# A change to a kernel

A Trainium2 kernel in raw Bass. Each change is traced through the code before it is run; then its result is given, and at the end why.

## The inputs

From the reference program:

~~~python
D_MODEL = 2048
BATCH = 1
SEQ = 256
DEPTH = 2
EPS = 1e-6
N_EVEN = (DEPTH + 1) // 2
N_ODD = DEPTH // 2
D_A = D_MODEL // 2
POOL_WINDOWS = (2, 4, 8, 16)
N_POOL_GROUPS = len(POOL_WINDOWS)
G_A = D_A // N_POOL_GROUPS
D_B = D_MODEL // 2
H_B = 4
DH_B = D_B // H_B
CHUNK = 128
D_IN_AB = D_A + 2 * D_B
D_MIX_AB = D_A + D_B
D_C = D_MODEL
CONV_K = 31
D_FF = ((8 * D_MODEL // 3 + 255) // 256) * 256
kernel_name = "hybrid_pool_sgu_conformer_block"
_drawn_inputs = setup_inputs
def setup_inputs(seed: int = 0) -> dict:
    key = jax.random.key(seed)
    ks = jax.random.split(key, 32)
    f32 = jnp.float32
    nrm = lambda k, shape, scale: (jax.random.normal(k, shape, f32) * scale).astype(f32)
    gain = lambda k, shape: 1.0 + 0.05 * jax.random.normal(k, shape, f32)
    bias = lambda k, shape: 0.02 * jax.random.normal(k, shape, f32)
    NE, NO, L = N_EVEN, N_ODD, DEPTH
    return {
        "x": jax.random.normal(ks[0], (BATCH, SEQ, D_MODEL), f32),
        "ab_norm_pre": gain(ks[1], (NE, D_MODEL)),
        "ab_w_in": nrm(ks[2], (NE, D_MODEL, D_IN_AB), D_MODEL ** -0.5),
        "a_w_group": nrm(ks[3], (NE, N_POOL_GROUPS, G_A, G_A), G_A ** -0.5),
        "a_scale": 0.5 + 0.1 * jax.random.normal(ks[4], (NE, D_A), f32),
        "b_ln_g": gain(ks[5], (NE, D_B)),
        "b_ln_b": bias(ks[6], (NE, D_B)),
        "b_w_s": nrm(ks[7], (NE, H_B, CHUNK, CHUNK), CHUNK ** -0.5),
        "b_b_s": gain(ks[8], (NE, H_B, CHUNK)),
        "ab_w_out": nrm(ks[9], (NE, D_MIX_AB, D_MODEL), D_MIX_AB ** -0.5),
        "ab_norm_post": gain(ks[10], (NE, D_MODEL)),
        "c_norm_pre": gain(ks[11], (NO, D_MODEL)),
        "c_w_pw1": nrm(ks[12], (NO, D_MODEL, 2 * D_C), D_MODEL ** -0.5),
        "c_b_pw1": bias(ks[13], (NO, 2 * D_C)),
        "c_w_dw": nrm(ks[14], (NO, CONV_K, D_C), CONV_K ** -0.5),
        "c_b_dw": bias(ks[15], (NO, D_C)),
        "c_ln_g": gain(ks[16], (NO, D_C)),
        "c_ln_b": bias(ks[17], (NO, D_C)),
        "c_w_pw2": nrm(ks[18], (NO, D_C, D_MODEL), D_C ** -0.5),
        "c_b_pw2": bias(ks[19], (NO, D_MODEL)),
        "c_norm_post": gain(ks[20], (NO, D_MODEL)),
        "f_norm_pre": gain(ks[21], (L, D_MODEL)),
        "f_w_gate": nrm(ks[22], (L, D_MODEL, D_FF), D_MODEL ** -0.5),
        "f_w_up": nrm(ks[23], (L, D_MODEL, D_FF), D_MODEL ** -0.5),
        "f_w_down": nrm(ks[24], (L, D_FF, D_MODEL), D_FF ** -0.5),
        "f_norm_post": gain(ks[25], (L, D_MODEL)),
    }
def setup_inputs(seed=0):
    import zlib
    import numpy as np
    out = dict(_drawn_inputs(seed))
    spreads = {}
    factors = {'b_ln_b': 5.994, 'c_b_pw1': 4.765, 'c_ln_b': 5.033, 'c_b_pw2': 3.196}
    for name, (base, spread) in spreads.items():
        noise = np.random.default_rng([zlib.crc32(name.encode()), seed]).standard_normal(out[name].shape)
        drawn = base * np.exp(spread * noise) if base else spread * noise
        out[name] = __import__('jax').numpy.asarray(drawn.astype(out[name].dtype))
    for name, factor in factors.items():
        out[name] = (out[name] * factor).astype(out[name].dtype)
    return out
~~~

## The kernel

This version passes the check below. Parts that the changes do not touch are left out, as marked.

~~~python
from contextlib import ExitStack
import concourse.bass as bass
import numpy as np
from concourse import mybir
F32 = mybir.dt.float32
F32R = mybir.dt.float32r
ALU = mybir.AluOpType
ACT = mybir.ActivationFunctionType
AX = mybir.AxisListType
P = 128
D = 2048
SEQ = 256
T = SEQ // P
KT = D // P
DA = D // 2
# ... lines 16 to 24 left out
UNIT = 1024
BANK = 512
# ... lines 27 to 29 left out
LAST = CCH - 1
PE_WARM = 6
TURN_WARM = 14
PAIRED = 5
# ... lines 34 to 46 stand in the diff
Q_A = 4
Q_U = 8
Q_OUT = 12
# ... lines 50 to 59 left out
X_PARTS = [(0, 1), (1, 2), (2, 4), (4, 8), (8, 12), (12, 16)]
# ... lines 61 to 64 left out
V_ASCALE = 64
V_BA, V_BG, V_BDW, V_LNG, V_LNB = 72, 88, 104, 120, 136
V_ALL = 152
# ... lines 68 to 71 left out
def used_count(q, s):
    return q * 4 + (s + 1)
# ... lines 74 to 87 left out
    return 8 * (b - 1) + (4 * t + c if b % 2 == 0 else by_tile_halves(t, c)) + 1
def turned(b, t, c):
    return 8 * (b - 1) + (4 * t + c if b == 2 else by_tile_halves(t, c)) + 1
# ... lines 91 to 97 stand in the diff
    return CLOSED * layer + n
def closed_count(layer, n):
    return 4 * ((CLOSED - 1) * layer + n)
# ... lines 101 to 104 left out
def trunk(nc, d_x, d_xT, d_consts, d_units, d_vecs, d_taps, d_ident, d_bs, d_lng, d_lnb, d_bpw2, d_post, d_hid, d_out):
    with ExitStack() as ctx:
        sb = lambda name, shape, dt=F32: ctx.enter_context(nc.sbuf_tensor(name, shape, dt))
        row = lambda name, shape, dt=F32: ctx.enter_context(nc.sbuf_tensor(name, shape, dt, align_bytes=ROW))
        sem = lambda name: ctx.enter_context(nc.semaphore(name))
        vecs = sb("vecs", [P, V_ALL])
# ... lines 111 to 121 left out
        xT_hi = row("xT_hi", [P, KT, SEQ], F32R)
        xT_lo = row("xT_lo", [P, KT, SEQ], F32R)
        raw = row("raw", [P, 4, UNIT])
        w_hi = row("w_hi", [P, 4, UNIT], F32R)
        w_lo = row("w_lo", [P, 4, UNIT], F32R)
        gpost = row("gpost", [P, D])
        tok = row("tok", [P, D])
        junk = row("junk", [P, 2, BANK], mybir.dt.bfloat16)
        rs_diag = tok[:, 0:T * P].rearrange("p (t n) -> p t n", n=P)
        acc = ctx.enter_context(nc.psum_tensor("acc", [P, 8, BANK], F32))
        with ExitStack() as m:
            mrow = lambda name, shape, dt=F32: m.enter_context(nc.sbuf_tensor(name, shape, dt, align_bytes=ROW))
            xT_raw = mrow("xT_raw", [P, KT, SEQ])
            c_raw = mrow("c_raw", [P, 4, UNIT])
        with ExitStack() as m:
            mb = lambda name, shape, dt=F32: m.enter_context(nc.sbuf_tensor(name, shape, dt))
            mrow = lambda name, shape, dt=F32: m.enter_context(nc.sbuf_tensor(name, shape, dt, align_bytes=ROW))
# ... lines 139 to 151 left out
        with ExitStack() as m:
            mb = lambda name, shape, dt=F32: m.enter_context(nc.sbuf_tensor(name, shape, dt))
            mrow = lambda name, shape, dt=F32: m.enter_context(nc.sbuf_tensor(name, shape, dt, align_bytes=ROW))
# ... lines 155 to 171 left out
            crs = mb("crs", [P, T])
        with ExitStack() as m:
            mb = lambda name, shape, dt=F32: m.enter_context(nc.sbuf_tensor(name, shape, dt))
# ... lines 175 to 183 stand in the diff
            mrow("under_early_hidden_hi", [P, FT - 8, SEQ])
            parts = mrow("parts", [P, 4, BANK])
            mrow("under_early_hidden_lo", [P, FT - 8, SEQ])
            gate_sum_lo = mrow("gate_sum_lo", [P, 3 * BANK], F32R)
        with ExitStack() as m:
            mrow = lambda name, shape, dt=F32: m.enter_context(nc.sbuf_tensor(name, shape, dt, align_bytes=ROW))
            mrow("under_hidden", [P, 2 * FT, SEQ])
            down_raw_sum = mrow("down_raw_sum", [P, 3 * BANK])
            down_sum_lo = mrow("down_sum_lo", [P, 3 * BANK], F32R)
        with ExitStack() as m:
            mrow = lambda name, shape, dt=F32: m.enter_context(nc.sbuf_tensor(name, shape, dt, align_bytes=ROW))
            mrow("under_hidden_again", [P, 2 * FT, SEQ])
            last_parts = mrow("last_parts", [P, 4, BANK])
        gate_raw_sum = gpost[:, 0:3 * BANK]
        first_parts = tok[:].rearrange("p (n c) -> p n c", c=BANK)
# ... lines 199 to 225 left out
        units_used = sem("units_used")
# ... lines 227 to 246 left out
        dve_step = sem("dve_step")
# ... lines 248 to 277 left out
        raw_corner_ready = sem("raw_corner_ready")
        raw_sum_ready = sem("raw_sum_ready")
# ... lines 280 to 285 stand in the diff
        rows_lo_ready = sem("rows_lo_ready")
        first_kept = sem("first_kept")
        parts_ready = sem("parts_ready")
        closed = sem("closed")
        token0_paused = sem("token0_paused")
        folded = sem("folded")
# ... lines 292 to 323 left out
        def wait_sum(eng, t, ready0, count0, q):
            if t == 0:
                eng.wait_ge(ready0, count0)
            else:
                eng.wait_ge(units_used, used_count(q, 3))
        def wait_y(eng, e, j, t):
            wait_sum(eng, t, y0_ready, 2 * e + j + 1, Y_LAST[e][j])
        def private_bank(z, t, h):
# ... lines 332 to 337 stand in the diff
            return tok[:, t * DA:t * DA + BANK].rearrange("p (i k b) -> p k i b", k=4, b=32)
        def by_token(hT, i, t):
# ... lines 340 to 346 left out
        def _(sp):
            def load(q, s):
                sp.dma_start(raw[:, s, :], d_units[q * 4 + s]).then_inc(raw_landed[s], 16)
            def load_xT(n):
                k0, k1 = X_PARTS[n]
                sp.dma_start(xT_raw[:, k0:k1, :], d_xT[:, k0:k1, :]).then_inc(xT_landed[n], 16)
            def load_half(s, h):
                hs = slice(h * BANK, (h + 1) * BANK)
                sp.dma_start(raw[:, s, hs], d_units[s, :, hs]).then_inc(first_landed[2 * s + h], 16)
            load_xT(0)
            sp.dma_start(vecs[:], d_vecs).then_inc(vecs_landed, 16)
# ... lines 358 to 388 left out
            def fetch_hidden(i, layer):
                for t in range(T):
                    sp.wait_ge(hid_stored[t], i * 16 + (FFC * layer + 1) * 16)
                    src = d_hid[t].rearrange("(i a) (q n) -> q a i n", a=32, n=P)
                    for quadrant in range(4):
                        dst = tok[32 * quadrant:32 * (quadrant + 1), t * DA:t * DA + BANK].rearrange("p (i n) -> p i n", n=P)
# ... lines 395 to 433 left out
        def _(pool):
# ... lines 435 to 446 left out
            def split(q, s):
                pool.wait_ge(hi_ready, hi_count(q, s))
                nc.gpsimd.tensor_tensor(w_lo[:, s, :], raw[:, s, :], w_hi[:, s, :],
                                        ALU.subtract).then_inc(lo_ready_pool, 1)
# ... lines 451 to 496 left out
            def add_pair(p):
# ... lines 498 to 501 left out
                first = (conv[:, 0:2, :], sq[:, 0]) if p == 1 else (conv_sum[:], sq_sum[:])
# ... lines 503 to 521 left out
        def _(act):
# ... lines 523 to 527 left out
            def hi_xin(n):
                k0, k1 = X_PARTS[n]
                act.wait_ge(xT_landed[n], 16)
                nc.scalar.activation(xT_hi[:, k0:k1, :], xT_raw[:, k0:k1, :], ACT.Copy).then_inc(xin_hi_ready, 1)
            def split(q, s, gain=None):
                act.wait_ge(raw_landed[s], landings(q, s) * 16)
                if not (isinstance(q, int) and q == 0):
                    act.wait_ge(units_used, used_count(q - 1, s))
                scale = 1.0 if gain is None else vecs[:, gain:gain + 1]
                nc.scalar.activation(w_hi[:, s, :], raw[:, s, :], ACT.Copy, scale=scale).then_inc(hi_ready, 1)
# ... lines 538 to 543 left out
            def split_quad(q, gain=None, k0=0):
                for s in range(4):
                    split(q, s, None if gain is None else gain + k0 + s)
# ... lines 547 to 569 left out
            def hi_xT(b, par, t, cs, gain=None):
                for c in cs:
                    act.wait_ge(x_turned, turned(b, t, c))
                    src = pairs(turn_bank(b, par, t, c))
                    dst = xT_hi[:, 4 * c:4 * c + 4, t * P:(t + 1) * P]
                    if gain is None:
                        nc.scalar.activation(dst, src, ACT.Copy).then_inc(xT_hi_ready, 1)
                    else:
                        for n in range(4):
# ... lines 579 to 584 stand in the diff
                split(q, 0, gain)
                split(q, 1, gain + 1)
# ... lines 587 to 591 left out
                split_quad(q + 1, gain, 4)
# ... lines 593 to 595 left out
                hi_xT(b, par, 1, (2, 3), gain)
                split(q + 2, 2)
# ... lines 598 to 604 stand in the diff
            hi_xin(0)
            act.wait_ge(vecs_landed, 16)
# ... lines 607 to 650 left out
            for g in range(4):
                act.wait_ge(group_ready, g + 1)
                for n in range(2):
                    k = 2 * g + n
                    last = nc.scalar.activation(mix_hi[:, k, :], acc[:, 4 + g, n * SEQ:(n + 1) * SEQ], ACT.Copy,
                                                scale=vecs[:, V_ASCALE + k:V_ASCALE + k + 1])
# ... lines 657 to 662 left out
            for g in range(4):
                act.wait_ge(gated_ready, g + 1)
                nc.scalar.activation(mix_hi[:, 8 + 2 * g:10 + 2 * g, :], vm[:, g * BANK:(g + 1) * BANK].rearrange(
                    "p (k n) -> p k n", n=SEQ), ACT.Copy).then_inc(gb_hi_ready, 1)
                split(Q_OUT + 1, g)
            split_quad(Q_OUT + 2)
            split_quad(Q_OUT + 3)
            split_quad(Q_OUT + 4)
            square_y(0, 0, 0, (0, 1))
            square_y(0, 0, 1, (0, 1))
            for k in range(5, 8):
                split_quad(Q_OUT + k)
# ... lines 675 to 680 stand in the diff
                        src = parts[:, 2 * t, :]
                    else:
                        wait_sum(act, t, gu0_ready, i + (11 * layer + 1), i * 4 + (q0 + 3))
                        src = acc[:, private_bank(par, t, 0), :]
                    nc.scalar.activation(tok[:, t * DA + BANK:(t + 1) * DA], src, ACT.Silu,
                                         scale=x_rs[:, t:t + 1]).then_inc(silu_ready, 1)
# ... lines 687 to 693 stand in the diff
                    act.wait_ge(raw_sum_ready, n)
# ... lines 695 to 728 stand in the diff
                    for c in range(FFC):
                        q = qd + j * FFC + c
                        if c in FAST_DOWN[j]:
                            split_fast(q, down_sum(layer, j, c), down_raw_sum[:])
# ... lines 733 to 739 stand in the diff
                            split_quad(q)
                        if j == 0 and c == 0:
                            silu(FFC - 1, 0)
                            silu(FFC - 1, 1)
                        if j == 0 and c < len(SUM_BATCHES):
                            a0, a1 = SUM_BATCHES[c]
                            act.wait_ge(units_used, used_count(qd - 1, 3))
                            hi_rows(rows + c + 2, hs_hi[:, a0:a1, :],
# ... lines 748 to 756 left out
            def spread_rs(b, t):
                act.wait_ge(x_rs_ready, 2 * b + t + 1)
                nc.scalar.activation(rs_diag[:, t, :], ident[:], ACT.Copy, scale=x_rs[:, t:t + 1]).then_inc(rs_diag_ready, 1)
            def hi_xc(t, ks):
                for k in ks:
                    act.wait_ge(x_turned, turned(2, t, k // 4))
                    nc.scalar.activation(xT_hi[:, k, t * P:(t + 1) * P], pairs(turn_bank(2, 1, t, k // 4))[:, k % 4, :], ACT.Copy,
                                         scale=vecs[:, c_gain + k:c_gain + k + 1]).then_inc(xc_hi_ready, 1)
# ... lines 765 to 795 left out
            def begin_taps(n):
# ... lines 797 to 802 left out
                nc.scalar.activation(acc[:, chain_bank(n), SEQ:2 * SEQ], gated[:, n % RING, 1:1 + SEQ], ACT.Copy,
                                     scale=taps[:, n, 1:2]).then_inc(taps_begun, 1)
# ... lines 805 to 809 left out
            def tap_pair(n, p):
                for i in range(2):
                    j = SINGLE + 2 * p + i
                    if p == 0:
                        if n:
                            act.wait_ge(pair_added, (PAIRED - 1) * n)
                        dst = acc[:, 6, i * SEQ:(i + 1) * SEQ]
                    else:
                        if n:
                            act.wait_ge(pair_added, (PAIRED - 1) * (n - 1) + p)
                        dst = prod[:, 2 * (p - 1) + i, :]
# ... lines 821 to 846 left out
            for i in range(LAST_PE):
# ... lines 848 to 853 left out
                nc.scalar.activation(prod[:, i % slots, :], gated[:, LAST % RING, j:j + SEQ], ACT.Copy,
                                     scale=taps[:, LAST, j:j + 1]).then_inc(prod_ready, 1)
# ... lines 856 to 860 left out
            for k in range(KT):
                act.wait_ge(c_normed, k + 1)
                nc.scalar.activation(conv[:, k, :], conv[:, k, :], ACT.Silu, bias=vecs[:, V_LNB + k:V_LNB + k + 1],
                                     scale=vecs[:, V_LNG + k:V_LNG + k + 1]).then_inc(c_silu, 1)
# ... lines 865 to 883 left out
            nc.scalar.activation(first_parts[:, 2, :], first_parts[:, 2, :], ACT.Copy, scale=y_rs[:, 1:2]).then_inc(last_scaled, 1)
        @block.vector
        def _(dve):
            steps = [0]
            def after(ins):
# ... lines 889 to 894 stand in the diff
            def split_halves(s, gain):
                for h in range(2):
                    hs = slice(h * BANK, (h + 1) * BANK)
                    dve.wait_ge(first_hi_ready, 2 * s + h + 1)
                    nc.vector.scalar_tensor_tensor(w_lo[:, s, hs], raw[:, s, hs], vecs[:, gain:gain + 1], w_hi[:, s, hs],
                                                   ALU.mult, ALU.subtract).then_inc(first_lo_ready, 1)
            def lo_xin(n):
                k0, k1 = X_PARTS[n]
                dve.wait_ge(xin_hi_ready, n + 1)
                nc.vector.tensor_tensor(xT_lo[:, k0:k1, :], xT_raw[:, k0:k1, :], xT_hi[:, k0:k1, :],
                                        ALU.subtract).then_inc(xin_lo_ready, 1)
            def split(q, s, gain=None):
                dve.wait_ge(hi_ready, hi_count(q, s))
                if gain is None:
                    ins = nc.vector.tensor_tensor(w_lo[:, s, :], raw[:, s, :], w_hi[:, s, :], ALU.subtract)
                else:
                    ins = nc.vector.scalar_tensor_tensor(w_lo[:, s, :], raw[:, s, :], vecs[:, gain:gain + 1], w_hi[:, s, :],
                                                         ALU.mult, ALU.subtract)
                ins.then_inc(lo_ready, 1)
            def split_quad(q, gain=None, k0=0):
                for s in range(4):
                    split(q, s, None if gain is None else gain + k0 + s)
# ... lines 917 to 939 left out
            def lo_xT(b, par, t, cs, gain=None):
                for c in cs:
# ... lines 942 to 944 left out
                    dst = xT_lo[:, 4 * c:4 * c + 4, t * P:(t + 1) * P]
                    if gain is None:
                        nc.vector.tensor_tensor(dst, src, hi, ALU.subtract).then_inc(xT_lo_ready, 1)
# ... lines 948 to 953 left out
            def join_rows(raw_sum, hi, lo, n):
                r = raw_sum[:, 0:n * BANK].rearrange("p (a c) -> p a c", c=BANK)
                nc.vector.tensor_tensor(r, hi, lo, ALU.add).then_inc(rows_joined, 1)
            def sum_rows(raw_sum, n, count):
                r = raw_sum[:, 0:n * BANK].rearrange("p (a c) -> p a c", c=BANK)
                a11, a21, a12, a22 = [r[:, :, i * P:(i + 1) * P] for i in range(4)]
                dve.wait_ge(rows_joined, count)
                after(nc.vector.tensor_tensor(a22, a21, a22, ALU.subtract))
                after(nc.vector.tensor_tensor(a21, a11, a21, ALU.subtract))
                after(nc.vector.tensor_tensor(a11, a22, a11, ALU.subtract))
                nc.vector.tensor_tensor(a12, a11, a12, ALU.add).then_inc(rows_ready, 1)
            def lo_rows(n, dst, raw_sum, hi):
# ... lines 966 to 971 stand in the diff
                add_y(e, par, 0, (0, 1))
                split(q, 0, gain)
# ... lines 974 to 989 left out
                lo_xT(b, par, 0, (2, 3), gain)
                split(q + 2, 1)
# ... lines 992 to 1004 stand in the diff
            for s in range(HALVED):
                split_halves(s, ab + s)
# ... lines 1007 to 1010 left out
            split_quad(Q_V + 1, ab, 4)
# ... lines 1012 to 1098 left out
            for g in range(4):
                dve.wait_ge(gb_hi_ready, g + 1)
                nc.vector.tensor_tensor(mix_lo[:, 8 + 2 * g:10 + 2 * g, :], vm[:, g * BANK:(g + 1) * BANK].rearrange(
                    "p (k n) -> p k n", n=SEQ), mix_hi[:, 8 + 2 * g:10 + 2 * g, :], ALU.subtract).then_inc(gb_lo_ready, 1)
# ... lines 1103 to 1110 left out
            def ffn(layer, q0, gain, par, e):
                def hidden(i, t):
                    dve.wait_ge(silu_ready, i * 2 + (22 * layer + t + 1))
                    up = parts[:, 2 * t + 1, :] if i in FAST_CHUNKS else acc[:, private_bank(par, t, 1), :]
                    nc.vector.scalar_tensor_tensor(tok[:, t * DA:t * DA + BANK], up, x_rs[:, t:t + 1],
                                                   tok[:, t * DA + BANK:(t + 1) * DA], ALU.mult, ALU.mult).then_inc(hid_ready, 1)
                def turn_hidden(i, t):
                    dve.wait_ge(hid_ready, i * 2 + (22 * layer + t + 1))
                    nc.vector.transpose(tok[:, t * DA + BANK:(t + 1) * DA],
                                        tok[:, t * DA:t * DA + BANK]).then_inc(hid_turned[t], 1)
                def lo_hid(i, t):
# ... lines 1122 to 1138 stand in the diff
                def split_fast(q, n, raw_sum, sum_lo):
                    split(q, 0)
                    split(q, 1)
# ... lines 1142 to 1149 stand in the diff
                    after(nc.vector.tensor_tensor(dst[:, 2, :], q7, dst[:, 1, :], ALU.add))
                    nc.vector.tensor_tensor(dst[:, 1, :], q5, dst[:, 1, :], ALU.subtract)
                    nc.vector.tensor_tensor(dst[:, 3, :], q5, dst[:, 2, :], ALU.subtract).then_inc(parts_ready, 1)
                def close(kept, z, dst, t, h):
                    dve.wait_ge(parts_ready, kept + 1)
                    part = dst[:, 2 * t + h, :]
                    nc.vector.tensor_tensor(part, acc[:, private_bank(z, t, h), :], part, ALU.add).then_inc(closed, 1)
                def fold(z, t, h):
                    y = acc[:, private_bank(z, t, h), :]
                    nc.vector.tensor_tensor(y, y, last_parts[:, 2 * t + h, :], ALU.add).then_inc(folded, 1)
                rows = (1 + len(SUM_BATCHES)) * layer
# ... lines 1161 to 1214 stand in the diff
                    lo_rows(rows + n + 2, hs_lo[:, a0:a1, :],
                            down_raw_sum[:, 0:(a1 - a0) * BANK].rearrange("p (a c) -> p a c", c=BANK), hs_hi[:, a0:a1, :])
                for j in range(2):
                    z = par if j else 1 - par
# ... lines 1219 to 1225 stand in the diff
                            a0, a1 = SUM_BATCHES[c]
                            k = 4 * (FAST_DOWN[1][0] + a0)
# ... lines 1228 to 1230 left out
                            if c == 1:
                                turn_hidden(FFC - 1, 0)
# ... lines 1233 to 1235 left out
                            dve.wait_ge(rows_lo_ready, rows + c + 1)
                            join_rows(down_raw_sum[:], first_tiles(hT_hi, k, a1 - a0), first_tiles(hT_lo, k, a1 - a0), a1 - a0)
                            split(q, 1)
                            sum_rows(down_raw_sum[:], a1 - a0, rows + c + 2)
                            split(q, 2)
                            if c == 3:
                                lo_hid(FFC - 1, 0)
                                lo_hid(FFC - 1, 1)
                            split(q, 3)
# ... lines 1245 to 1251 stand in the diff
                                    fold(z, 1, h)
                                dve.wait_ge(token0_paused, layer + 1)
                                for h in range(2):
                                    fold(z, 0, h)
                            split(q, 2)
                            split(q, 3)
                        else:
                            split_quad(q)
# ... lines 1260 to 1264 left out
                        if j == 1 and c == 0:
                            for t in range(T):
                                wait_sum(dve, t, y0_ready, 2 * e + 1, qd + FFC - 1)
                                for h in range(2):
                                    close(closing(layer, CLOSED - 2), 1 - z, first_parts, t, h)
                        if j == 1 and c == 1:
                            gain_y(e, par, 0, (0, 1))
                            gain_y(e, par, 1, (0, 1))
# ... lines 1273 to 1279 stand in the diff
                for k in ks:
                    if k % 4 == 0:
                        dve.wait_ge(xc_hi_ready, conv_parted(t, k + 3))
                    ts = slice(t * P, (t + 1) * P)
                    nc.vector.scalar_tensor_tensor(xT_lo[:, k, ts], pairs(turn_bank(2, 1, t, k // 4))[:, k % 4, :],
                                                   vecs[:, c_gain + k:c_gain + k + 1], xT_hi[:, k, ts],
                                                   ALU.mult, ALU.subtract).then_inc(xc_lo_ready, 1)
# ... lines 1287 to 1427 left out
        def _(pe):
# ... lines 1429 to 1471 left out
            def turn_x(b, par, t, cs):
                for c in cs:
# ... lines 1474 to 1481 left out
                    for n in range(4):
                        k = 4 * c + n
                        src, dst = x[:, t, k * P:(k + 1) * P], pairs(turn_bank(b, par, t, c))[:, n, :]
# ... lines 1485 to 1606 left out
            def product(bank, a_hi, a_lo, b_hi, b_lo, start=False, stop=False, resumed=False):
                mm(acc[:, bank, :], a_hi, b_hi, start=start, stop=False, skip_group_check=resumed)
# ... lines 1609 to 1627 stand in the diff
                    wait_split(q, s)
                    for t in range(T):
                        last = unit_by_token(s, hi, lo, k0 + s, z, t, False, s == 3 and (stop is not None or pause == t),
                                             resumed=resumed)
                        if t == T - 1:
                            last.then_inc(units_used, 1)
                        elif stop is not None and s == 3:
                            last.then_inc(stop, 1)
            def ffn(layer, q0, b, y_par, par):
                pool = layer == 1
                open_ffn(q0, b, y_par, par, pool)
                x_quads(q0, b, y_par, par, gu0_ready, pool)
                rows = (1 + len(SUM_BATCHES)) * layer
# ... lines 1641 to 1649 stand in the diff
                    else:
                        pe.wait_ge(hid_ready, i * 2 + 22 * layer)
# ... lines 1652 to 1660 stand in the diff
                            quad(q + c, xT_hi, xT_lo, k, z, stop=stop)
                qd = q0 + Q_FF
                pe.wait_ge(hT_lo_ready, 22 * layer + 20)
                for j in range(2):
                    z = par if j else 1 - par
                    fast = FAST_DOWN[j]
                    for c in range(FFC):
# ... lines 1668 to 1671 left out
                        if j == 1 and c == 0:
                            pe.wait_ge(parts_ready, closing(layer, CLOSED - 1))
                        if c == fast[0]:
                            if j:
                                pe.wait_ge(closed, closed_count(layer, CLOSED - 1))
# ... lines 1677 to 1817 left out
    vecs = [ab_norm_pre[0], f_norm_pre[0], c_norm_pre[0], f_norm_pre[1], a_scale[0], c_b_pw1[0], c_b_dw[0],
            c_ln_g[0], c_ln_b[0]]
# ... lines 1820 to 1842 left out
~~~

## The check

Each version is built for the chip and then run in the instruction-level simulator with its race detector on. The run must end, and the outputs must be finite and agree with the reference within bounds. A version can fail by a data race, a semaphore race, a deadlock, NaN or inf, wrong values, a read of memory that it has not written, or a refusal by the build. The simulator fills memory that was never written with NaN and refuses most reads of bytes that still belong to an earlier tile.

## Change 1, to the kernel above

~~~diff
--- before.py
+++ after.py
@@ -34,13 +34,17 @@
 SINGLE = TAPS - 2 * PAIRED
 LAST_PE = 16
 LAST_DVE = TAPS - LAST_PE
-FAST_QUADS = (1, 2)
 TILE_ORDER = (0, 2, 3, 1)
 FAST_CHUNKS = range(1, FFC - 1)
+RESCALED = ((4, 4), (0, 2), (2, 2))
+def fast_quads(i):
+    if i not in FAST_CHUNKS:
+        return ()
+    return (2, 3) if i == FAST_CHUNKS[0] else (1, 2, 3)
 FAST_DOWN = (range(4, 10), range(2, 10))
 DOWN_PAIRS = 8
 SUM_BATCHES = ((2, 4), (4, 6), (6, 8), (0, 2))
-GATE_SUMS = len(FAST_QUADS) * len(FAST_CHUNKS)
+GATE_SUMS = sum(len(fast_quads(i)) for i in FAST_CHUNKS)
 LAYER_SUMS = GATE_SUMS + len(FAST_DOWN[0]) + len(FAST_DOWN[1])
 CLOSED = len(FAST_CHUNKS) + 2
 Q_V = 0
@@ -91,7 +95,7 @@
 def parted(b, t, c):
     return 8 * ((b - 1) // 2) + by_tile_halves(t, c) + 1
 def gate_sum(layer, i, c):
-    return LAYER_SUMS * layer + len(FAST_QUADS) * (i - 1) + FAST_QUADS.index(c) + 1
+    return LAYER_SUMS * layer + sum(len(fast_quads(n)) for n in range(1, i)) + fast_quads(i).index(c) + 1
 def down_sum(layer, j, c):
     return LAYER_SUMS * layer + GATE_SUMS + (len(FAST_DOWN[0]) if j else 0) + c - FAST_DOWN[j][0] + 1
 def closing(layer, n):
@@ -175,9 +179,8 @@
             mrow = lambda name, shape, dt=F32: m.enter_context(nc.sbuf_tensor(name, shape, dt, align_bytes=ROW))
             hT_hi = mrow("hT_hi", [P, FT, SEQ], F32R)
             hT_lo = mrow("hT_lo", [P, FT, SEQ], F32R)
-            xs_hi = mrow("xs_hi", [P, 2, BANK], F32R)
-            xs_lo = mrow("xs_lo", [P, 2, BANK], F32R)
-            mrow("between", [P, 2, BANK])
+            xs_hi = mrow("xs_hi", [P, 3, BANK], F32R)
+            xs_lo = mrow("xs_lo", [P, 3, BANK], F32R)
             sum_hi = mrow("sum_hi", [P, 3 * BANK], F32R)
         with ExitStack() as m:
             mrow = lambda name, shape, dt=F32: m.enter_context(nc.sbuf_tensor(name, shape, dt, align_bytes=ROW))
@@ -280,6 +283,10 @@
         sum_hi_ready = sem("sum_hi_ready")
         sum_lo_ready = sem("sum_lo_ready")
         sums_used = sem("sums_used")
+        shared_filled = sem("shared_filled")
+        x_joined = sem("x_joined")
+        x_scaled_hi = sem("x_scaled_hi")
+        x_scaled = sem("x_scaled")
         rows_joined = sem("rows_joined")
         rows_ready = sem("rows_ready")
         rows_hi_ready = sem("rows_hi_ready")
@@ -332,6 +339,9 @@
             return 4 * z + 2 * t + h
         def shared_bank(z, n):
             return 4 * (1 - z) + n
+        def joined(n):
+            k0, k = RESCALED[n]
+            return (gpost[:, 3 * BANK:] if n else tok[:, 0:DA]).rearrange("p (k c) -> p k c", k=k)
         def first_tiles(hi, k, n):
             return hi[:, k:k + 4 * n, :].rearrange("p (a k) c -> p a (k c)", k=4)[:, :, 0:BANK]
         def fetched(t):
@@ -579,6 +589,13 @@
                             g = gain + 4 * c + n
                             last = nc.scalar.activation(dst[:, n, :], src[:, n, :], ACT.Copy, scale=vecs[:, g:g + 1])
                         last.then_inc(xT_hi_ready, 1)
+            def scale_hi(layer, n, gain):
+                act.wait_ge(x_joined, len(RESCALED) * layer + n + 1)
+                k0, ks = RESCALED[n]
+                for k in range(ks):
+                    g = gain + k0 + k
+                    last = nc.scalar.activation(xT_hi[:, k0 + k, :], joined(n)[:, k, :], ACT.Copy, scale=vecs[:, g:g + 1])
+                last.then_inc(x_scaled_hi, 1)
             def open_ffn(e, par, q, gain):
                 b = e + 1
                 square_y(e, par, 0, (2, 3))
@@ -598,7 +615,11 @@
                 split(q + 2, 3)
                 square_x(b, 0, range(4))
                 square_x(b, 1, range(4))
-                split_quad(q + 3)
+                split(q + 3, 0)
+                scale_hi(e // 2, 0, gain)
+                split(q + 3, 1)
+                split(q + 3, 2)
+                split(q + 3, 3)
             ab = V_PRE["ab"]
             act.wait_ge(consts_set, 1)
             nc.scalar.activation(warm[:], pow_exp[:], ACT.Square)
@@ -675,6 +696,7 @@
             open_ffn(0, 0, Q_F0, V_PRE["f0"])
             def ffn(layer, q0, gain, par, e):
                 act.wait_ge(x_rs_ready, 2 * (e - 1) + 4)
+                act.wait_ge(x_scaled, len(RESCALED) * layer + 1)
                 def silu(i, t):
                     if i in FAST_CHUNKS:
                         act.wait_ge(closed, closed_count(layer, i - 1) + t + 1)
@@ -687,7 +709,7 @@
                 def hi_hid(i, t):
                     act.wait_ge(hid_fetched[t], i * 64 + (FFC * layer + 1) * 64)
                     nc.scalar.activation(by_token(hT_hi, i, t), fetched(t), ACT.Copy).then_inc(hT_hi_ready, 1)
-                def split_fast(q, n, raw_sum):
+                def split_fast(q, n, raw_sum, rescale=False):
                     act.wait_ge(raw_corner_ready, n)
                     split(q, 0)
                     split(q, 1)
@@ -695,34 +717,36 @@
                     if n > 1:
                         act.wait_ge(sums_used, n - 1)
                     nc.scalar.activation(sum_hi[:], raw_sum, ACT.Copy).then_inc(sum_hi_ready, 1)
+                    if rescale:
+                        scale_hi(layer, 2, gain)
                     split(q, 2)
                     split(q, 3)
-                def keep_first(n, z, dst, kept):
-                    act.wait_ge(sums_used, n)
+                def keep_first(filled, z, dst):
+                    act.wait_ge(shared_filled, filled)
                     nc.scalar.activation(dst[:, 0, :], acc[:, shared_bank(z, 0), :], ACT.Copy).then_inc(first_kept, 1)
                 def hi_rows(n, dst, src):
                     act.wait_ge(rows_ready, n)
                     nc.scalar.activation(dst, src, ACT.Copy).then_inc(rows_hi_ready, 1)
                 rows = (1 + len(SUM_BATCHES)) * layer
-                hi_rows(rows + 1, xs_hi[:], gate_raw_sum[:, 0:2 * BANK].rearrange("p (a c) -> p a c", c=BANK))
+                hi_rows(rows + 1, xs_hi[:], gate_raw_sum.rearrange("p (a c) -> p a c", c=BANK))
                 for i in range(1, FFC):
-                    split_quad(i * 4 + q0, gain, 0)
+                    q = i * 4 + q0
+                    split_quad(q, *(gain, 0) if i == 1 else ())
                     silu(i - 1, 0)
                     silu(i - 1, 1)
                     for c in range(1, 4):
-                        if i in FAST_CHUNKS and c in FAST_QUADS:
-                            split_fast(i * 4 + q0 + c, gate_sum(layer, i, c), gate_raw_sum)
-                        elif i in FAST_CHUNKS:
-                            split(i * 4 + q0 + c, 0, gain + 4)
-                            split(i * 4 + q0 + c, 1, gain + 5)
-                            keep_first(gate_sum(layer, i, FAST_QUADS[-1]), par if i % 2 == 0 else 1 - par, parts, i)
-                            split(i * 4 + q0 + c, 2, gain + 6)
-                            split(i * 4 + q0 + c, 3, gain + 7)
+                        if c in fast_quads(i):
+                            split_fast(q + c, gate_sum(layer, i, c), gate_raw_sum, i == 1 and c == 2)
                         else:
-                            split_quad(i * 4 + q0 + c, *(gain, 4) if c == 3 else ())
+                            for s in range(4):
+                                split(q + c, s)
+                                if i == 1 and c == 1 and s == 2:
+                                    scale_hi(layer, 1, gain)
                         if c == 2:
                             hi_hid(i - 1, 0)
                             hi_hid(i - 1, 1)
+                    if i in FAST_CHUNKS:
+                        keep_first(2 * closing(layer, i - 1) + 1, par if i % 2 == 0 else 1 - par, parts)
                 qd = q0 + Q_FF
                 for j in range(2):
                     z = par if j else 1 - par
@@ -733,7 +757,7 @@
                         elif c == FFC - 1:
                             split(q, 0)
                             split(q, 1)
-                            keep_first(down_sum(layer, j, FAST_DOWN[j][-1]), z, last_parts if j else first_parts, j)
+                            keep_first(2 * closing(layer, CLOSED - 2 + j) + 2, z, last_parts if j else first_parts)
                             split(q, 2)
                             split(q, 3)
                         else:
@@ -889,6 +913,10 @@
                 steps[0] += 1
                 ins.then_inc(dve_step, 1)
                 dve.wait_ge(dve_step, steps[0])
+            def step(ins):
+                steps[0] += 1
+                ins.then_inc(dve_step, 1)
+                return steps[0]
             def lo_const(s):
                 dve.wait_ge(c_hi_ready, 1 if s == 3 else s + 2)
                 nc.vector.tensor_tensor(c_lo[:, s, :], c_raw[:, s, :], c_hi[:, s, :], ALU.subtract).then_inc(c_lo_ready, 1)
@@ -966,6 +994,21 @@
                 dve.wait_ge(rows_hi_ready, n)
                 dve.wait_ge(rows_ready, n)
                 nc.vector.tensor_tensor(dst, raw_sum, hi, ALU.subtract).then_inc(rows_lo_ready, 1)
+            def join_x(layer, n, q, s):
+                dve.wait_ge(units_used, used_count(q, s))
+                if n == 2:
+                    dve.wait_ge(x_scaled, len(RESCALED) * layer + n)
+                k0, ks = RESCALED[n]
+                nc.vector.tensor_tensor(joined(n), xT_hi[:, k0:k0 + ks, :], xT_lo[:, k0:k0 + ks, :], ALU.add).then_inc(x_joined, 1)
+            def scale_lo(layer, n, gain):
+                dve.wait_ge(x_joined, len(RESCALED) * layer + n + 1)
+                dve.wait_ge(x_scaled_hi, len(RESCALED) * layer + n + 1)
+                k0, ks = RESCALED[n]
+                for k in range(ks):
+                    g = gain + k0 + k
+                    last = nc.vector.scalar_tensor_tensor(xT_lo[:, k0 + k, :], joined(n)[:, k, :], vecs[:, g:g + 1],
+                                                          xT_hi[:, k0 + k, :], ALU.mult, ALU.subtract)
+                last.then_inc(x_scaled, 1)
             def open_ffn(e, par, q, gain):
                 b = e + 1
                 mean_square(y_sums, y_var, 0, y_square(e, 0, 3) + 1, y_var_ready)
@@ -992,13 +1035,19 @@
                 lo_xT(b, par, 1, (2, 3), gain)
                 split(q + 2, 2)
                 split(q + 2, 3)
+                join_x(e // 2, 0, q + 1, 3)
                 for t in range(T):
                     mean_square(x_sums, x_var, t, x_square(b, t, 3) + 1, x_var_ready)
-                split_quad(q + 3)
+                split(q + 3, 0)
+                split(q + 3, 1)
+                scale_lo(e // 2, 0, gain)
+                split(q + 3, 2)
+                split(q + 3, 3)
                 dve.wait_ge(xT_lo_ready, parted(b, 1, 3))
+                dve.wait_ge(x_scaled, len(RESCALED) * (e // 2) + 1)
                 dve.wait_ge(y_gained, 8 * e + 8)
-                join_rows(gate_raw_sum, first_tiles(xT_hi, 8, 2), first_tiles(xT_lo, 8, 2), 2)
-                sum_rows(gate_raw_sum, 2, (1 + len(SUM_BATCHES)) * (e // 2) + 1)
+                join_rows(gate_raw_sum, first_tiles(xT_hi, 4, 3), first_tiles(xT_lo, 4, 3), 3)
+                sum_rows(gate_raw_sum, 3, (1 + len(SUM_BATCHES)) * (e // 2) + 1)
             ab = V_PRE["ab"]
             lo_xin(0)
             dve.wait_ge(vecs_landed, 16)
@@ -1122,17 +1171,26 @@
                     dve.wait_ge(hT_hi_ready, i * 2 + (22 * layer + t + 1))
                     nc.vector.tensor_tensor(by_token(hT_lo, i, t), fetched(t), by_token(hT_hi, i, t),
                                             ALU.subtract).then_inc(hT_lo_ready, 1)
-                def sum_units(q, n, raw_sum):
+                sum_step = {}
+                def pair_halves(q):
+                    return [raw[:, s, h * BANK:(h + 1) * BANK] for s in range(2) for h in range(2)]
+                def begin_sums(q, n, raw_sum):
                     if n > 1:
                         dve.wait_ge(sum_lo_ready, n - 1)
                     for s in range(2):
                         dve.wait_ge(raw_landed[s], landings(q, s) * 16)
-                    b11, b12, b21, b22 = [raw[:, s, h * BANK:(h + 1) * BANK] for s in range(2) for h in range(2)]
-                    t3, t2, t4 = [raw_sum[:, n * BANK:(n + 1) * BANK] for n in range(3)]
-                    after(nc.vector.tensor_tensor(t3, b12, b22, ALU.add))
+                    b11, b12, b21, b22 = pair_halves(q)
+                    sum_step[q] = step(nc.vector.tensor_tensor(raw_sum[:, 0:BANK], b12, b22, ALU.add))
+                def sum_corner(q, raw_sum):
+                    b11, b12, b21, b22 = pair_halves(q)
+                    dve.wait_ge(dve_step, sum_step[q])
                     nc.vector.tensor_tensor(b12, b11, b12, ALU.add).then_inc(raw_corner_ready, 1)
-                    after(nc.vector.tensor_tensor(t2, t3, b11, ALU.add))
-                    nc.vector.tensor_tensor(t4, t2, b21, ALU.add).then_inc(raw_sum_ready, 1)
+                    sum_step[q] = step(nc.vector.tensor_tensor(raw_sum[:, BANK:2 * BANK], raw_sum[:, 0:BANK], b11, ALU.add))
+                def end_sums(q, raw_sum):
+                    b11, b12, b21, b22 = pair_halves(q)
+                    dve.wait_ge(dve_step, sum_step[q])
+                    nc.vector.tensor_tensor(raw_sum[:, 2 * BANK:3 * BANK], raw_sum[:, BANK:2 * BANK], b21, ALU.add).then_inc(
+                        raw_sum_ready, 1)
                 def lo_sums(n, raw_sum, sum_lo):
                     dve.wait_ge(sum_hi_ready, n)
                     nc.vector.tensor_tensor(sum_lo, raw_sum, sum_hi[:], ALU.subtract).then_inc(sum_lo_ready, 1)
@@ -1142,8 +1200,8 @@
                     lo_sums(n, raw_sum, sum_lo)
                     split(q, 2)
                     split(q, 3)
-                def add_parts(n, kept, z, dst):
-                    dve.wait_ge(sums_used, n)
+                def add_parts(kept, z, dst):
+                    dve.wait_ge(shared_filled, 2 * kept + 2)
                     dve.wait_ge(first_kept, kept + 1)
                     q6, q7, q5 = [acc[:, shared_bank(z, i), :] for i in (1, 2, 3)]
                     after(nc.vector.tensor_tensor(dst[:, 1, :], q6, dst[:, 0, :], ALU.add))
@@ -1161,54 +1219,80 @@
                 for i in range(1, FFC):
                     z = par if i % 2 == 0 else 1 - par
                     q = i * 4 + q0
-                    fast = FAST_QUADS if i in FAST_CHUNKS else ()
+                    fast = fast_quads(i)
                     kept = closing(layer, i - 2)
                     for s in range(3):
-                        split(q, s, gain + s)
+                        split(q, s, gain + s if i == 1 else None)
                     if i - 1 in FAST_CHUNKS:
                         for t in range(T):
                             wait_sum(dve, t, gu0_ready, i + 11 * layer, q - 1)
                             close(kept, 1 - z, parts, t, 0)
-                    split(q, 3, gain + 3)
+                    split(q, 3, gain + 3 if i == 1 else None)
                     if i - 1 not in FAST_CHUNKS:
                         dve.wait_ge(x_rs_ready, 2 * (e - 1) + 4)
                         hidden(i - 1, 0)
                         hidden(i - 1, 1)
-                        lo_rows(rows + 1, xs_lo[:], gate_raw_sum[:, 0:2 * BANK].rearrange("p (a c) -> p a c", c=BANK), xs_hi[:])
+                        lo_rows(rows + 1, xs_lo[:], gate_raw_sum.rearrange("p (a c) -> p a c", c=BANK), xs_hi[:])
                     if 1 in fast:
-                        dve.wait_ge(rows_lo_ready, rows + 1)
-                        sum_units(q + 1, gate_sum(layer, i, 1), gate_raw_sum)
-                    if i - 1 in FAST_CHUNKS:
+                        begin_sums(q + 1, gate_sum(layer, i, 1), gate_raw_sum)
+                        close(kept, 1 - z, parts, 0, 1)
+                        sum_corner(q + 1, gate_raw_sum)
+                        close(kept, 1 - z, parts, 1, 1)
+                        end_sums(q + 1, gate_raw_sum)
+                    elif i - 1 in FAST_CHUNKS:
                         for t in range(T):
                             close(kept, 1 - z, parts, t, 1)
                     split(q + 1, 0)
                     split(q + 1, 1)
                     if 1 in fast:
                         lo_sums(gate_sum(layer, i, 1), gate_raw_sum, gate_sum_lo[:])
+                    if i == 1:
+                        join_x(layer, 1, q, 1)
                     if i - 1 in FAST_CHUNKS:
                         dve.wait_ge(closed, closed_count(layer, i - 1))
                         hidden(i - 1, 0)
                         hidden(i - 1, 1)
                     split(q + 1, 2)
-                    turn_hidden(i - 1, 0)
-                    turn_hidden(i - 1, 1)
+                    if i == 1:
+                        scale_lo(layer, 1, gain)
                     split(q + 1, 3)
+                    if i == 1:
+                        join_x(layer, 2, q, 3)
+                        dve.wait_ge(rows_lo_ready, rows + 1)
                     if 2 in fast:
-                        sum_units(q + 2, gate_sum(layer, i, 2), gate_raw_sum)
+                        begin_sums(q + 2, gate_sum(layer, i, 2), gate_raw_sum)
+                        turn_hidden(i - 1, 0)
+                        sum_corner(q + 2, gate_raw_sum)
+                        turn_hidden(i - 1, 1)
+                        end_sums(q + 2, gate_raw_sum)
+                    else:
+                        turn_hidden(i - 1, 0)
+                        turn_hidden(i - 1, 1)
                     split(q + 2, 0)
                     split(q + 2, 1)
                     if 2 in fast:
                         lo_sums(gate_sum(layer, i, 2), gate_raw_sum, gate_sum_lo[:])
+                    if i == 1:
+                        scale_lo(layer, 2, gain)
                     split(q + 2, 2)
                     split(q + 2, 3)
-                    lo_hid(i - 1, 0)
-                    lo_hid(i - 1, 1)
-                    split(q + 3, 0, gain + 4)
-                    split(q + 3, 1, gain + 5)
+                    if 3 in fast:
+                        begin_sums(q + 3, gate_sum(layer, i, 3), gate_raw_sum)
+                        lo_hid(i - 1, 0)
+                        sum_corner(q + 3, gate_raw_sum)
+                        lo_hid(i - 1, 1)
+                        end_sums(q + 3, gate_raw_sum)
+                    else:
+                        lo_hid(i - 1, 0)
+                        lo_hid(i - 1, 1)
+                    split(q + 3, 0)
+                    split(q + 3, 1)
+                    if 3 in fast:
+                        lo_sums(gate_sum(layer, i, 3), gate_raw_sum, gate_sum_lo[:])
+                    split(q + 3, 2)
+                    split(q + 3, 3)
                     if fast:
-                        add_parts(gate_sum(layer, i, fast[-1]), closing(layer, i - 1), z, parts)
-                    split(q + 3, 2, gain + 6)
-                    split(q + 3, 3, gain + 7)
+                        add_parts(closing(layer, i - 1), z, parts)
                 qd = q0 + Q_FF
                 def lo_batch(n):
                     a0, a1 = SUM_BATCHES[n]
@@ -1219,7 +1303,6 @@
                     parts_of = last_parts if j else first_parts
                     for c in range(FFC):
                         q = qd + j * FFC + c
-                        last_fast = FAST_DOWN[j][-1]
                         if c in FAST_DOWN[j]:
                             split_fast(q, down_sum(layer, j, c), down_raw_sum[:], down_sum_lo[:])
                         elif j == 0 and c < len(SUM_BATCHES):
@@ -1245,7 +1328,7 @@
                         elif c == FFC - 1:
                             split(q, 0)
                             split(q, 1)
-                            add_parts(down_sum(layer, j, last_fast), closing(layer, CLOSED - 2 + j), z, parts_of)
+                            add_parts(closing(layer, CLOSED - 2 + j), z, parts_of)
                             if j:
                                 dve.wait_ge(parts_ready, closing(layer, CLOSED))
                                 for h in range(2):
@@ -1273,7 +1356,9 @@
                         if c + 1 in FAST_DOWN[j]:
                             if j == 0 and c + 1 == FAST_DOWN[0][0]:
                                 dve.wait_ge(rows_lo_ready, rows + 1 + len(SUM_BATCHES))
-                            sum_units(q + 1, down_sum(layer, j, c + 1), down_raw_sum[:])
+                            begin_sums(q + 1, down_sum(layer, j, c + 1), down_raw_sum[:])
+                            sum_corner(q + 1, down_raw_sum[:])
+                            end_sums(q + 1, down_raw_sum[:])
             ffn(0, Q_F0, V_PRE["f0"], 1, 1)
             c_gain = V_PRE["c"]
             def lo_xc(t, ks):
@@ -1609,19 +1694,22 @@
                 mm(acc[:, bank, :], a_hi, b_lo, start=False, stop=False, skip_group_check=resumed)
                 return mm(acc[:, bank, :], a_lo, b_hi, start=False, stop=stop, skip_group_check=resumed)
             def fast_pair(q, n, z, hi, lo, k, rows_hi, rows_lo, sum_lo, first, last, pause=False):
+                def filled(ins):
+                    if last:
+                        ins.then_inc(shared_filled, 1)
                 a11, a12, a22 = [[m[:, k + i, t * P:(t + 1) * P] for m in (hi, lo)] for i, t in ((0, 0), (1, 0), (1, 1))]
                 s2, s3, s4, s1 = [[m[:, i * P:(i + 1) * P] for m in (rows_hi, rows_lo)] for i in range(4)]
                 b = [[[m[:, s, h * BANK:(h + 1) * BANK] for m in (w_hi, w_lo)] for h in range(2)] for s in range(2)]
                 t3, t2, t4 = [[m[:, i * BANK:(i + 1) * BANK] for m in (sum_hi[:], sum_lo)] for i in range(3)]
                 wait_split(q, 0)
-                product(shared_bank(z, 0), *a11, *b[0][0], start=first, stop=last)
+                filled(product(shared_bank(z, 0), *a11, *b[0][0], start=first, stop=last))
                 product(shared_bank(z, 3), *s1, *b[0][1], start=first, stop=last).then_inc(units_used, 1)
                 wait_split(q, 1)
                 product(private_bank(z, 0, 0), *a12, *b[1][0], resumed=pause)
                 product(private_bank(z, 0, 1), *s4, *b[1][1], resumed=pause).then_inc(units_used, 1)
                 pe.wait_ge(sum_lo_ready, n)
                 product(shared_bank(z, 2), *s3, *t3, start=first, stop=last)
-                product(shared_bank(z, 1), *s2, *t2, start=first, stop=last)
+                filled(product(shared_bank(z, 1), *s2, *t2, start=first, stop=last))
                 product(private_bank(z, 1, 0), *a22, *t4, stop=last and pause, resumed=pause).then_inc(sums_used, 1)
             def plain_units(q, ss, hi, lo, k0, z, stop=None, pause=None, resumed=False):
                 for s in ss:
@@ -1641,9 +1729,11 @@
                 for i in range(1, FFC):
                     z = par if i % 2 == 0 else 1 - par
                     q = i * 4 + q0
-                    fast = FAST_QUADS if i in FAST_CHUNKS else ()
+                    fast = fast_quads(i)
                     if i - 1 in FAST_CHUNKS:
                         pe.wait_ge(parts_ready, closing(layer, i - 1))
+                    if i == 2:
+                        pe.wait_ge(x_scaled, len(RESCALED) * (layer + 1))
                     quad(q, xT_hi, xT_lo, 0, z, start=True)
                     if i - 1 in FAST_CHUNKS:
                         pe.wait_ge(closed, closed_count(layer, i - 1))
@@ -1652,9 +1742,11 @@
                     for c in range(1, 4):
                         stop = gu0_ready if c == 3 else None
                         k = 4 * TILE_ORDER[c]
+                        if i == 1 and c == 3:
+                            pe.wait_ge(x_scaled, len(RESCALED) * layer + 1)
                         if c in fast:
                             pe.wait_ge(rows_lo_ready, rows + 1)
-                            fast_pair(q + c, gate_sum(layer, i, c), z, xT_hi, xT_lo, k, xs_hi[:, c - 1, :], xs_lo[:, c - 1, :],
+                            fast_pair(q + c, gate_sum(layer, i, c), z, xT_hi, xT_lo, k, xs_hi[:, TILE_ORDER[c] - 1, :], xs_lo[:, TILE_ORDER[c] - 1, :],
                                       gate_sum_lo[:], c == fast[0], c == fast[-1])
                             plain_units(q + c, (2, 3), xT_hi, xT_lo, k, z, stop)
                         else:
~~~

### Trace

1. The diff, in order.
- Constants: `FAST_QUADS` becomes `fast_quads(i)`; `RESCALED` is new; `GATE_SUMS` and `gate_sum` follow.
- SBUF: `xs_hi`, `xs_lo` grow to 3 rows, `between` goes.
- Semaphores `shared_filled`, `x_joined`, `x_scaled_hi`, `x_scaled`; view `joined(n)` on `tok` or `gpost`.
- ACT: `scale_hi`; calls in `open_ffn` and `ffn`; weight gains dropped after chunk 1; `keep_first` moves to chunk end and waits on `shared_filled`.
- DVE: `step`, `join_x`, `scale_lo`; `sum_units` split in three and interleaved with `close`, `turn_hidden`, `lo_hid`; `add_parts` waits on `shared_filled`.
- PE: two `x_scaled` waits, `filled` increments, row index `TILE_ORDER[c] - 1`.

2. Counts. FFC = 5632/512 = 11, so `FAST_CHUNKS` is 1..9. Chunk 1 gives (2, 3), chunks 2..9 give (1, 2, 3): 2 + 24 = 26 sums. `gate_sum(0,1,2)` = 1, `(0,1,3)` = 2, `(0,2,1)` = 3, `(0,9,3)` = 26; the first down sum is 27. The sequence is unbroken.

3. Layout. FT = 44, so the two hidden arrays take 90112 bytes. Formerly `xs_hi`, `xs_lo` and `between` took 3 × 4096 = 12288; now 2 × 6144 = 12288. `sum_hi` stays at 102400. The new `xs_lo` is 96256..102400, exactly `down_sum_lo`, and `xs_hi` is exactly `down_raw_sum`. Can a down write hit rows that PE still reads? The first down rows follow a split of `qd`, whose hi part waits `used_count(q - 1, s)` with q - 1 in chunk 10. The last rows are read in chunk 9, and the Trainium skill's TensorE page says matmuls start and complete in program order. No overlap in time.

4. Which tiles carry the gain? In chunk 0, ACT gives gain to the weights of `q` and `q + 1`, while tiles 8..15 are scaled in `hi_xT`. Tiles 0..7 thus start bare. `RESCALED` repairs 4..7, then 0..1, then 2..3. Chunk 1 quad 0 reads bare tiles 0..3 with `split_quad(q, *(gain, 0) if i == 1 else ())`, and DVE uses `gain + s if i == 1`. Chunk 1 quad 3 reads tiles 4..7, scaled, with plain weights. Chunk 2 onward everything is scaled and every split is plain, chunk 10 included. Each gain is applied once.

5. Overwriting `xT`. `join_x(.., 0, q + 1, 3)` waits for the last unit reading tiles 4..7. `join_x(layer, 1, q, 1)` waits for units 0 and 1 of chunk 1 quad 0, and only tiles 0, 1 are rewritten; `join_x(layer, 2, q, 3)` waits for units 2 and 3. `scale_hi` waits `x_joined`, `scale_lo` waits `x_joined` and `x_scaled_hi`. The DVE page warns that a same-engine read-after-write needs a semaphore; the `x_joined` wait supplies it. Readers: PE waits 3·layer + 1 before chunk 1 quad 3 and 3·(layer + 1) before chunk 2. For layer 0 these are 1 and 3, for layer 1 they are 4 and 6; `e // 2` gives 0 and 1 for e = 0 and 2. Closed.

6. Scratch. `joined(0)` is `tok[:, 0:1024]` as 4 × 256. `silu(0, 0)` writes columns 512..1023; ACT first waits `x_scaled` at 3·layer + 1. `hidden(0, 0)` writes 0..511 on DVE after `silu_ready`, hence later still. `joined(1)` and `joined(2)` share `gpost[:, 1536:2048]`, 2 × 256. The second join waits `x_scaled` at 3·layer + 2, which implies ACT has read the first. `gate_raw_sum` is 0..1535, disjoint. The earlier post gain in `gpost` is released by `y_gained`, waited before `join_rows` and so before `joined(1)`. The next load of `gpost` and the earlier users of `tok` stand in left-out lines.

7. Row sums. `first_tiles(xT_hi, 4, 3)` takes tiles 4,5 / 8,9 / 12,13. Quad 1 has k = 8, row 1; quad 2 has k = 12, row 2; quad 3 has k = 4, row 0. The index agrees. Tiles 4,5 are awaited by `x_scaled`, 8..15 by `parted(b, 1, 3)`. The three rows fill all 1536 columns of `gate_raw_sum`; the first `begin_sums` is chunk 1 quad 2, after `dve.wait_ge(rows_lo_ready, rows + 1)`.

8. The split sums. `begin_sums` writes columns 0..511 and records a step. `sum_corner` waits that step, covering both the read of b12 before its overwrite and the value it reads; `end_sums` waits the next one. `close`, `turn_hidden` and `lo_hid` do not touch `dve_step`, `raw` or `raw_sum`. ACT starts on `raw` only after `raw_corner_ready`; b12 is not read by `end_sums`. `begin_sums` for n waits `sum_lo_ready` n - 1, so the old sums are consumed. The order of closes stays (0,0), (1,0), (0,1), (1,1), which `silu` relies on.

9. PSUM. Each closing fills two counts: 2·kept + 1 after shared bank 0, 2·kept + 2 after shared bank 1. Between them PE writes shared 3, private banks, then shared 2. In-order completion makes the second count cover banks 1, 2 and 3. ACT reads bank 0 while PE is on others, so no bank is met twice. Eleven closings per layer match `CLOSED` = 11: chunk 1 waits 1 and 2, chunk 9 waits 17 and 18, the down halves 19, 20 and 21, 22. The next chunk's `start=True` on those banks waits `parts_ready`, after `first_kept`. With quad 3 fast, `plain_units` still stops the private banks and increments `gu0_ready`.

10. Deadlock in chunk 1. DVE: split (q+1,0), (q+1,1), `join_x` 1, split (q+1,2), `scale_lo` 1, split (q+1,3), `join_x` 2. ACT: split (q+1,2), `scale_hi` 1, split (q+1,3). Each needs only earlier entries. In quad 2, ACT places `scale_hi` 2 after `sum_hi`, and DVE places `scale_lo` 2 after `lo_sums`. At chunk end, `add_parts` needs `first_kept`; ACT reaches `keep_first` after split (q+3,3), which of PE's work needs only quad 2. PE's next chunk waits last. In `open_ffn`, DVE's split (q+3,1) follows ACT's `scale_hi` 0, whose join was issued earlier. No cycle.

11. Is `turn_hidden` delayed dangerously? It now follows `begin_sums(q + 2)`, which waits for `raw_landed` of that quad. A queue that held the store of the turned hidden ahead of those loads would block. The queue order of stores and loads is left out, so nothing printed makes that cycle. `lo_hid` after `begin_sums(q + 3)` has only the tensors already fetched to read, and `hi_hid` on ACT does not wait on it.

12. Legality. New ACT and DVE operands are SBUF views starting at partition 0, with fp32 scalars as elsewhere; four more semaphores are allocated. Adding hi and lo back in fp32 and rescaling costs only rounding.

13. Weighing: no fault is established. The riskiest new access is the in-place rewrite of `xT` during chunk 1, closed by the `units_used` wait in `join_x` and PE's `x_scaled` wait. The remaining doubt is the unprinted load and store order of step 11. The forecast is a pass.

Verdict before the run: it passes the check (chance of passing: 73 in 100).

### Result

The version failed with a data race.

~~~text
PsumBankConflict: PSUM bank conflict (core 0): DVE READ(acc) and the earlier PE WRITE(acc) both use PSUM bank 6, partitions 0-31, and nothing orders them: the earlier instruction is PE instruction #4316 and engine DVE is only synchronized with PE instructions through #4313.
Prior Instruction I-14559 :  PE Matmult out=[dt.float32@acc_set+3072:[[4096, 128], [1, 512]]] in=[dt.float32r@sum_hi_set+1024:[[1536, 128], [1, 512]], dt.float32r@hT_lo_set+9600:[[11264, 128], [1, 128]]] start_tensor_calc=False stop_tensor_calc=True tile_size=(128, 128) tile_position=(0, 0)  update:S[sums_used]++1
Current Instruction I-7007 : DVE TensorTensor wait:S[parts_ready]>=11 out=[dt.float32@acc_set+3072:[[4096, 128], [1, 512]]] in=[dt.float32@acc_set+3072:[[4096, 128], [1, 512]], dt.float32@last_parts_set+1024:[[2048, 128], [1, 512]]] op=AluOpType.add  update:S[folded]++1
~~~

## Trying a fix

The message sets the `fold` of layer 0 (`parts_ready>=11`, bank 6 = `private_bank(1, 1, 0)`) against PE #4316, the last matmul of the `*a22, *t4` product, which increments `sums_used`. DVE is ordered only through #4313, the end of the shared bank 1 product and its `shared_filled`. The change replaced the `sums_used` wait of `add_parts` by `shared_filled`; that wait had also guarded `fold`. The count 26 + 6 + 8 = 40 must be awaited before `fold`, not in every `add_parts`. The same slip stands in the last `keep_first`: `last_parts[:, 0, :]` shares its bytes with `down_raw_sum` columns 0..511, which `lo_sums` reads. Bank 0's product precedes PE's `sum_lo_ready` wait, so `shared_filled` does not cover that read. ACT needs `sum_lo_ready` there.

~~~diff
--- before.py
+++ after.py
@@ -758,4 +758,5 @@
                             split(q, 0)
                             split(q, 1)
+                            act.wait_ge(sum_lo_ready, down_sum(layer, j, FAST_DOWN[j][-1]))
                             keep_first(2 * closing(layer, CLOSED - 2 + j) + 2, z, last_parts if j else first_parts)
                             split(q, 2)
@@ -1331,4 +1332,5 @@
                             add_parts(closing(layer, CLOSED - 2 + j), z, parts_of)
                             if j:
+                                dve.wait_ge(sums_used, down_sum(layer, j, FAST_DOWN[j][-1]))
                                 dve.wait_ge(parts_ready, closing(layer, CLOSED))
                                 for h in range(2):
~~~

`sums_used` at 40, and 80 for layer 1, puts #4316 before both folds of token 1, as the passing version did. The ACT wait orders the last `lo_sums` before the write of `last_parts`; its `sum_hi` input is already issued by ACT, so no cycle arises. No space or count changes. The remaining risk is a second fault in the moved row sums or scratch views, resting on left-out load and store waits. Chance of passing: 80 in 100.

The patched version passed the check.

The run confirms that the patch clears the conflict; it was not run on a chip. The DVE `sums_used` wait cures the fault and gives up only overlap between that product and what DVE does after it. The ACT hunk, untested alone, adds no order. The cause says "`shared_filled` does not cover that read", but `+ 2` makes ACT wait 20 and 22, after PE's `sum_lo_ready` wait. Nor "must" the wait stand outside `add_parts`: there it would cure too.

## Why change 1 failed

A count does not order what PE does after its increment. In `fast_pair` the product into `private_bank(z, 1, 0)` comes after the second `filled(...)` and carries only `sums_used`. Before the change `add_parts` waited for that count, on the same engine and ahead of `fold`. On a chip, the Trainium skill's PSUM page says a TensorE write and a VectorE access to one bank and quadrant at once raise an error and can spoil data.

The trace in hindsight. Step 9 went wrong. It matched the two `shared_filled` increments to shared banks 0 to 3, but never asked what else the old `dve.wait_ge(sums_used, n)` in `add_parts` had covered. The `close` calls of token 1 have `wait_sum` in front, which `fold` does not.

Step 9 also misstates two counts. In the down halves `keep_first` is called with `2 * closing(layer, CLOSED - 2 + j) + 2`, so in layer 0 ACT waits 20 and 22, not 19 and 21. The stricter wait matters: it keeps the write of `last_parts[:, 0, :]` behind the last `lo_sums`, whose source shares those bytes.

Step 11's doubt about the order of stores and loads was not borne out by the patched version, which keeps those lines and passes.

To carry over. When a wait is moved to an earlier increment on the producer, list every read and write that the producer makes between the new and the old increment. Then check each later access to the same bytes, or to the same PSUM bank, that had relied on the old wait, directly or by standing after it in program order. Here that access is `fold`, which stands after `add_parts` on DVE.
